# A change to a kernel

A Trainium2 kernel in raw Bass. Each change is traced through the code before it is run; then its result is given, and at the end why.

## The inputs

From the reference program:

~~~python
D_MODEL = 1024
BATCH = 1
SEQ = 1024
DEPTH = 1
DEC_BATCH = 8
DEC_SEQ = 4
PAST_LEN = 8192
PAGE_SIZE = 128
MIX_WIDTH = D_MODEL
CONV_CH = MIX_WIDTH // 2
CONV_K = 3
N_HEADS = 4
V_HEAD = (MIX_WIDTH - CONV_CH) // N_HEADS
QK_HEAD = V_HEAD // 2
ROT_DIM = QK_HEAD // 4
ROPE_THETA = 500000.0
D_FF = -(-8 * D_MODEL // (3 * 256)) * 256
Q_BLOCK = 128
N_MOD = 6
ALPHA = (2.0 * DEPTH) ** 0.25
BETA = (8.0 * DEPTH) ** -0.25
LN_EPS = 1e-5
SPLITS = (CONV_CH, CONV_CH, CONV_CH, N_HEADS * 2 * QK_HEAD, N_HEADS * 2 * QK_HEAD, N_HEADS * V_HEAD)
SPLIT_IDX = tuple(int(i) for i in np.cumsum(SPLITS)[:-1])
IN_WIDTH = sum(SPLITS)
kernel_name = 'hybrid_shortconv_diffattn_step'
~~~

The reference program's inputs, by name, type and shape:

~~~text
x_prompt: float32 [1, 1024, 1024]
x_sample: float32 [8, 4, 1024]
c_prompt: float32 [1, 1024]
c_sample: float32 [8, 1024]
cache_k: float32 [1, 640, 128, 4, 128]
cache_v: float32 [1, 640, 128, 4, 128]
state_conv: float32 [1, 8, 2, 512]
page_table: int32 [8, 64]
w_ada: float32 [1, 1024, 6144]
b_ada: float32 [1, 6144]
w_in: float32 [1, 1024, 3072]
conv_w: float32 [1, 3, 512]
lambda_q1: float32 [1, 64]
lambda_k1: float32 [1, 64]
lambda_q2: float32 [1, 64]
lambda_k2: float32 [1, 64]
subln_g: float32 [1, 128]
w_out: float32 [1, 1024, 1024]
ln1_g: float32 [1, 1024]
ln1_b: float32 [1, 1024]
w_gate: float32 [1, 1024, 2816]
w_up: float32 [1, 1024, 2816]
w_down: float32 [1, 2816, 1024]
ln2_g: float32 [1, 1024]
ln2_b: float32 [1, 1024]
~~~

## The kernel

This version passes the check below. Parts that the changes do not touch are left out, as marked.

~~~python
import math
from contextlib import ExitStack, contextmanager
import numpy as np
import concourse.bass as bass
from concourse import mybir
F32 = mybir.dt.float32
F32R = mybir.dt.float32r
I32 = mybir.dt.int32
ALU = mybir.AluOpType
ACT = mybir.ActivationFunctionType
AX_X = mybir.AxisListType.X
ds = bass.ds
P = 128
QUAD = 32
BANK = 512
ROPE_THETA = 500000.0
LN_EPS = 1e-5
MASKED = -1.0e30
class Shapes:
    def __init__(self, s):
        self.T, self.D = s["x_prompt"][1:]
        self.B, self.S = s["x_sample"][:2]
# ... lines 23 to 73 left out
def build(nc, z, io, const_at, n_const):
    T, D, B, S, H, HD, F = z.T, z.D, z.B, z.S, z.H, z.HD, z.F
    KC, NT, CH, NCH, NF, BS, AW, CC = z.KC, z.NT, z.CH, z.NCH, z.NF, z.BS, z.AW, z.CC
    QK = HD // 2
    SCORE_SCALE = QK ** -0.5
    WB = 256
    FT = WB // P
    GP, RING = 4, 4
    REVS = z.PAGES // (GP * RING)
    NEW0 = z.PAGES * QUAD
    SC = NEW0 + QUAD
    assert z.MODS * D // BANK == 2 * z.MODS
    NG = F // WB
    NB_IN, NB_OUT = z.IN // WB, D // WB
    lam_init = 0.8 - 0.6 * math.exp(-0.3 * 0)
    with ExitStack() as ctx:
        base = [16512]
        def place(name, shape, dt, at):
            return nc.alloc_sbuf_tensor_at(name, shape, dt, offset=at)
        def keep(name, shape, dt=F32):
            n = int(np.prod(shape[1:])) * 4
            at = base[0]
            base[0] += -(-n // 32) * 32
            return place(name, shape, dt, at)
        class Area:
            def __init__(self, at):
                self.at = at
            def __call__(self, name, shape, dt=F32):
                n = int(np.prod(shape[1:])) * 4
                t = place(name, shape, dt, self.at)
                self.at += -(-n // 32) * 32
                return t
        psum = ctx.enter_context(nc.psum_tensor("psum", [P, 8, BANK], F32))
        def sem(name):
            return ctx.enter_context(nc.semaphore(name))
        consts_at = base[0]
        consts = keep("consts", [P, n_const])
        C = lambda name: consts[:, const_at[name][0]:const_at[name][1]]
        ident = C("ident")
# ... lines 113 to 123 left out
        NEG_LAM, COEF = small[:, 6:7], small[:, 8:9]
# ... lines 125 to 202 left out
        h_s = place("h_s", [QUAD, WB], F32, y_s_at + 4 * WB)
        h_t_s_at = ar.at
        h_t_s = ar("h_t_s", [P, NF, QUAD])
# ... lines 206 to 224 left out
        q_store = nc.dram_tensor("q_store", (T, AW), F32, kind="Internal").ap()
        y_conv_store = nc.dram_tensor("y_conv_store", (CC, T), F32, kind="Internal").ap()
        u_ext = nc.dram_tensor("u_ext", (B, S + 2, CC), F32, kind="Internal").ap()
        h_store = nc.dram_tensor("h_store", (F, T), F32, kind="Internal").ap()
# ... lines 229 to 241 left out
        dve_step = sem("dve_step")
        consts_in, c_in, vectors_in, bias_in = sem("consts_in"), sem("c_in"), sem("vectors_in"), sem("bias_in")
        bias_zeroed, silu_zeroed, c_turned, silu_ready = (
            sem("bias_zeroed"), sem("silu_zeroed"), sem("c_turned"), sem("silu_ready"))
# ... lines 246 to 255 left out
        s_done, s_quads_free, s_folded, s_fold_free = (
            sem("s_done"), sem("s_quads_free"), sem("s_folded"), sem("s_fold_free"))
# ... lines 258 to 261 left out
            sem("s_conv_ready"), sem("s_roped"), sem("s_stored"), sem("u_ext_in"))
        q_wide_ready, q_all_done, q_all_kept = sem("q_wide_ready"), sem("q_all_done"), sem("q_all_kept")
        conv_s_in, v_in_rows, qk_in = sem("conv_s_in"), sem("v_in_rows"), sem("qk_in")
        y_conv_kept, y_conv_in, k_rows_turned, k_t_ready = (
            sem("y_conv_kept"), sem("y_conv_in"), sem("k_rows_turned"), sem("k_t_ready"))
        rows_turned, head_ready = sem("rows_turned"), sem("head_ready")
        scores_done, neg_max, score_banks_free = sem("scores_done"), sem("neg_max"), sem("score_banks_free")
        a_ready, a_turned, a_t_ready = sem("a_ready"), sem("a_turned"), sem("a_t_ready")
        pv_done, o_free = sem("pv_done"), sem("o_free")
        k_in = [sem(f"k_in{g}") for g in range(RING)]
        v_in = [sem(f"v_in{g}") for g in range(RING)]
        pages_in = sem("pages_in")
        k_free, v_free, scored, s_bank_free = sem("k_free"), sem("v_free"), sem("scored"), sem("s_bank_free")
        q_ready, new_scored, max_ready, max_turned = (
            sem("q_ready"), sem("new_scored"), sem("max_ready"), sem("max_turned"))
        max_spread, max_back, negmax_ready, exp_done = (
            sem("max_spread"), sem("max_back"), sem("negmax_ready"), sem("exp_done"))
        p_turned, p_by_act, p_by_dve = sem("p_turned"), sem("p_by_act"), sem("p_by_dve")
        o_scaled_ready, o_t_done, o_t_kept = (
            sem("o_scaled_ready"), sem("o_t_done"), sem("o_t_kept"))
        sq_ready, sq_root, o_normed, o_turned, o_hi_done, o_banks_free = (
            sem("sq_ready"), sem("sq_root"), sem("o_normed"), sem("o_turned"), sem("o_hi_done"), sem("o_banks_free"))
        ys_ready, o_aggregated = sem("ys_ready"), sem("o_aggregated")
        os_sq, os_mean, os_root, ys_turned = sem("os_sq"), sem("os_mean"), sem("os_root"), sem("ys_turned")
        y_hi_done, y_lo_done = sem("y_hi_done"), sem("y_lo_done")
        x1_in, ln_in, var_ready, root_ready, norm_ready, x1_ready, x1_scaled, moments_in, x1_odd_ready, xs_normed = (
            sem("x1_in"), sem("ln_in"), sem("var_ready"), sem("root_ready"), sem("norm_ready"), sem("x1_ready"),
            sem("x1_scaled"), sem("moments_in"), sem("x1_odd_ready"), sem("xs_normed"))
        gate_free, up_free, gs_taken, hs_ready, hs_turned, us_taken = (
            sem("gate_free"), sem("up_free"), sem("gs_taken"), sem("hs_ready"), sem("hs_turned"), sem("us_taken"))
        h_stored, x1_times_g = sem("h_stored"), sem("x1_times_g")
        h_in = [sem(f"h_in{j}") for j in range(NF // 2)]
        d_in = [sem(f"d_in{j}") for j in range(4)]
        d_hi_done, d_split, d_used, down_done, down_free = (
            sem("d_hi_done"), sem("d_split"), sem("d_used"), sem("down_done"), sem("down_free"))
        down_quads_in, down_folded, down_s_free = sem("down_quads_in"), sem("down_folded"), sem("down_s_free")
        y_ready, y_pool_ready, y_stored = sem("y_ready"), sem("y_pool_ready"), sem("y_stored")
        TILES = ([i for i in range(NT) if i % 4 in (0, 3)], [i for i in range(NT) if i % 4 in (1, 2)])
        assert 2 * H == B and NT == 2 * REVS and RING == 4 and REVS <= 4
        MISC, ROWS, OUT = 4, 5, 7
        down_bank = lambda par, pair: 0 if pair == DB - 1 else (1, 5)[par] + pair
        POOL_TILES = range(1, NT, 3)
        TPC = CH // P
        UNITS = NCH * KC
        PAIRS = NF // 2
        TB = min(4, NT)
        DB = NT // 2
        MIX0, FF0 = NB_IN, NB_IN + NB_OUT
        PART_ORDER = (0, 1, 3, 4, 2, 5)
        cols_of = "cchhbb"
        in_cols = [2 * CC, 2 * CC + WB, 0, WB, CC, CC + WB] + [3 * CC + WB * j for j in range(6)]
        def stage_end(eng, n):
            eng.drain().then_inc(stage_done, 1)
            eng.wait_ge(stage_done, 4 * n)
        def chain(eng, steps):
            count = [0, 0]
            def link(ins):
                count[1] += 1
                ins.then_inc(steps, 1)
                eng.wait_ge(steps, count[0] + count[1])
            @contextmanager
            def loop(turns, links):
                first = count[0] + count[1]
                with eng.Fori(0, turns) as i:
                    count[0], count[1] = first + i * links, 0
                    yield i
                    assert count[1] == links, (count[1], links)
                count[0], count[1] = first + turns * links, 0
            return link, loop
        def regroup(copy, j):
            got = psum[QUAD * j:QUAD * (j + 1), 0:REVS, :].rearrange("p r n -> p (r n)").rearrange(
                "p (g h a q) -> p g h a q", h=H, a=4, q=8)
            to = p_t[:].rearrange("p (g j) (h q) -> p g j h q", j=4, q=8)
            for a in range(4):
                last = copy(to[QUAD * a:QUAD * (a + 1), :, j], got[:, :, :, a, :])
            return last
        def rope(x1_, x2_, cos, sin, tmp, link, done):
            v = nc.vector
            v.tensor_tensor(tmp[0], x1_, cos, ALU.mult)
            v.tensor_tensor(tmp[1], x2_, sin, ALU.mult)
            v.tensor_tensor(tmp[2], x2_, cos, ALU.mult)
            link(v.tensor_tensor(tmp[3], x1_, sin, ALU.mult))
            v.tensor_tensor(x1_, tmp[0], tmp[1], ALU.subtract)
            v.tensor_tensor(x2_, tmp[2], tmp[3], ALU.add).then_inc(done, 1)
        block = ctx.enter_context(nc.Block())
        def load_pages(eng, par):
            def group(pages, ring, landed, free, b, r, g):
                for j in range(GP):
                    page = eng.value_load(page_row[0:1, ds((b * REVS + r) * (RING * GP) + (g * GP + j), 1)],
                                          min_val=0, max_val=z.POOL - 1)
                    if j == 0:
                        eng.wait_ge(free, (b * REVS + r) * RING + g + 1)
                    eng.dma_start(ring[:, g, j, :], pages[ds(page, 1)].rearrange("o p d -> p (o d)")
                                  ).then_inc(landed[g], 16)
            keys, values = (k_pages, k_ring, k_in, k_free), (v_pages, v_ring, v_in, v_free)
            with eng.Fori(0, REVS) as r:
                for g in range(par, RING, 2):
                    group(*keys, 0, r, g)
# ... lines 360 to 367 left out
        def fetch_head(eng, h):
            for rows, src in ((k_rows, k_out), (q_rows, q_store)):
                eng.dma_start(rows[:], src[:, ds(h * HD, HD)].rearrange("(t p) n -> p t n", p=P)).then_inc(qk_in, 16)
        @block.sync
        def _(sp):
            sp.dma_start(consts[:], io["consts"]).then_inc(consts_in, 16)
            sp.dma_start(c_rows[0:1, :], io["c_prompt"]).then_inc(c_in, 16)
            sp.dma_start(c_rows[1:1 + B, :], io["c_sample"]).then_inc(c_in, 16)
            def load_ada(s, n):
                sp.dma_start(ada_w[:, s], w_ada[:, :, ds(n * BANK, BANK)]).then_inc(ada_in[s], 16)
            load_ada(0, 2 * PART_ORDER[0])
            load_ada(1, 2 * PART_ORDER[0] + 1)
# ... lines 380 to 393 left out
            def load_w(n, w, col):
                if not isinstance(n, int) or n >= 2:
                    sp.wait_ge(s_folded, n - 1)
                s = n % 2
                sp.dma_start(w_raw[:, s], w[:, :, ds(col, WB)]).then_inc(w_in_sem[s], 16)
            for c in range(NCH):
                sp.dma_start(x_rows[:, c * TPC:(c + 1) * TPC, :], x_dram[c * CH:(c + 1) * CH, :].rearrange("(t p) d -> p t d", p=P)
# ... lines 401 to 405 left out
            def store_z(m):
                if m < 4:
                    sp.wait_ge(roped, m + 1)
                else:
                    sp.wait_ge(tm_free, TB + NT * (m + 1))
                to = (q_store, k_out, v_out)[m // 2]
                sp.dma_start(to[:, (m % 2) * WB:(m % 2 + 1) * WB].rearrange("(t p) n -> p t n", p=P),
                             z_rows[:, m % 2]).then_inc(z_stored[m % 2], 16)
            for n in range(2, NB_IN):
# ... lines 415 to 421 left out
                if n - 2 >= 6:
                    store_z(n - 8)
            sp.wait_ge(fm_free, 2 + 6 * FT)
            sp.dma_start(y_conv_store.rearrange("(f p) t -> p f t", p=P), y_conv[:]).then_inc(y_conv_kept, 16)
            store_z(4)
# ... lines 427 to 460 left out
            def load_ff(i, which):
                sp.wait_ge(s_folded, FF0 - 1 + which + 2 * i)
                sp.dma_start(w_raw[:, which], (w_gate, w_up)[which][:, :, ds(i * WB, WB)]).then_inc(w_in_sem[which], 16)
            sp.sem_inc(h_stored, 16)
            load_ff(0, 0)
            load_ff(0, 1)
            def store_h(i):
                sp.wait_ge(up_free, 2 + FT + i * FT)
                sp.dma_start(h_store[ds(i * WB, WB), :].rearrange("(f p) t -> p f t", p=P), h_out[:]).then_inc(h_stored, 16)
            with sp.Fori(0, NG - 1) as i:
                load_ff(i + 1, 0)
# ... lines 472 to 475 left out
            def load_d(nb, pp):
                if pp >= 4:
                    sp.wait_ge(d_used, nb * NF + 4 + 2 * (pp - 3))
                elif not isinstance(nb, int):
                    before = max(p for p in range(PAIRS) if p % 4 == pp)
                    sp.wait_ge(d_used, nb * NF - NF + 4 + 2 * (before + 1))
                sp.dma_start(d_raw[:, pp % 4], w_down[:, 2 * pp:2 * pp + 2, ds(nb * WB, WB)]).then_inc(d_in[pp % 4], 16)
            h_view = h_store.rearrange("(k p) t -> p k t", p=P)
            sp.wait_ge(h_stored, 16 * NG)
            for pp in range(PAIRS):
                if pp == PAIRS - 1:
                    sp.wait_ge(h_stored, 16 * (NG + 1))
                sp.dma_start(h_all[:, 2 * pp:2 * pp + 2, :], h_view[:, 2 * pp:2 * pp + 2, :]).then_inc(h_in[pp], 16)
                load_d(0, pp)
# ... lines 490 to 532 left out
        def _(pe):
            mm, turn = nc.tensor.matmul, nc.tensor.transpose
            pe.wait_ge(consts_in, 16)
            pe.wait_ge(c_in, 32)
            for k in range(KC):
# ... lines 538 to 540 left out
            def ada_fold(i):
# ... lines 542 to 550 left out
                for who, rows in (("pick_prompt", P), ("pick_sample", QUAD)):
                    for j in range(D // BANK):
                        pe.wait_ge(gates_kept, 1 + len(gate_folds))
                        mm(psum[0:rows, 5 + j, :], C(who), ada_out[:, part * D + j * BANK:part * D + (j + 1) * BANK],
                           start=True, stop=True).then_inc(gates_done, 1)
                        gate_folds.append(1)
            gate_folds = []
# ... lines 558 to 570 left out
            def turn_unit(rows, u, c, k):
                pe.wait_ge(x_banks_free, u + 1)
                for t in range(TPC):
                    last = turn(psum[:, u % 4, t * P:(t + 1) * P], rows[:, c * TPC + t, k * P:(k + 1) * P], ident)
                last.then_inc(x_turned, 1)
# ... lines 576 to 579 left out
            def turn_sample():
                for k in range(KC):
                    last = turn(psum[:, 4, k * QUAD:(k + 1) * QUAD], xs_rows[:, k * P:(k + 1) * P], ident[0:QUAD, 0:QUAD])
                last.then_inc(xs_turned, 1)
# ... lines 584 to 587 left out
            def sample_product(n, s):
                pe.wait_ge(w_lo_done, n + 1)
                pe.wait_ge(s_quads_free, n + 1)
                for k in range(KC):
                    q = QUAD * (k % 4)
                    last = mm(psum[q:q + QUAD, 4 + s, 0:WB], x_t_s[:, k, :], w_raw[:, s, k, :],
                              start=k < 4, stop=k >= KC - 4)
                last.then_inc(s_done, 1)
            def sample_fold(n, s, free, value):
                pe.wait_ge(s_quads_free, n + 3)
                pe.wait_ge(free, value)
                mm(psum[0:QUAD, 6 + s, 0:WB], C("quad_fold"), s_quads[:, s, :],
                   start=True, stop=True).then_inc(s_folded, 1)
            PARTS = ((w_hi, x_hi), (w_hi, x_lo), (w_lo, x_hi))
            def by_feature(s, ft):
                for k in range(KC):
                    for j, (w, x) in enumerate(PARTS):
                        for c in range(NCH):
                            last = mm(psum[:, 2 * ft + c, 0:CH], w[:, s, k, ft * P:(ft + 1) * P], x[:, k, c * CH:(c + 1) * CH],
                                      start=k == 0 and j == 0, stop=k == KC - 1 and j == 2)
                return last
            def by_token(s, t):
                for k in range(KC):
                    for j, (w, x) in enumerate(PARTS):
                        last = mm(psum[:, t % TB, 0:WB], x[:, k, t * P:(t + 1) * P], w[:, s, k, :],
                                  start=k == 0 and j == 0, stop=k == KC - 1 and j == 2)
                return last
            with pe.Fori(0, 3) as i:
                for s in range(2):
                    n = 2 * i + s
                    sample_product(n, s)
                    for ft in range(FT):
                        pe.wait_ge(fm_free, FT * n + ft + 1)
                        by_feature(s, ft).then_inc(fm_done, 1)
                    sample_fold(n, s, s_fold_free, n + 1)
            def token_blocks(first, count, tm_before):
                with pe.Fori(0, count // 2) as i:
                    for s in range(2):
                        n = first + 2 * i + s
                        sample_product(n, s)
                        for t in range(NT):
                            pe.wait_ge(tm_free, tm_before + (2 * i + s) * NT + t + 1)
                            by_token(s, t).then_inc(tm_done, 1)
                        sample_fold(n, s, s_fold_free, n + 1)
            pe.wait_ge(fm_free, 2 + 6 * FT)
            token_blocks(6, 6, 0)
            pe.wait_ge(q_wide_ready, 1)
# ... lines 635 to 640 left out
            def turn_head_keys(h):
                pe.wait_ge(qk_in, 32 * h + 32)
                pe.wait_ge(a_t_ready, h * NT + 1)
                for t in range(NT):
                    last = turn(psum[:, ROWS + t // 4, (t % 4) * P:(t % 4 + 1) * P], k_rows[:, t, :], ident)
                last.then_inc(k_rows_turned, 1)
            def turn_head_queries(h):
                pe.wait_ge(k_t_ready, h + 1)
                for t in range(NT):
                    last = turn(psum[:, ROWS + t // 4, (t % 4) * P:(t % 4 + 1) * P], q_rows[:, t, :], ident)
                last.then_inc(rows_turned, 1)
            def scores(n, i, c):
                pe.wait_ge(score_banks_free, 2 * n + c + 1)
                pe.wait_ge(a_t_ready, n + 1)
                for k0 in range(0, (i + 1) * P, BANK):
                    w = min(BANK, (i + 1) * P - k0)
                    last = mm(psum[:, ROWS + k0 // BANK, 0:w], q_zero[:, c, i * P:(i + 1) * P], k_t[:, k0:k0 + w],
                              start=True, stop=True)
                last.then_inc(scores_done, 1)
            def turn_rows(n, i):
                pe.wait_ge(a_ready, n + 2)
                for j in range(i + 1):
                    last = turn(psum[:, ROWS + j // 4, (j % 4) * P:(j % 4 + 1) * P], a_rows[:, j * P:(j + 1) * P], ident)
                last.then_inc(a_turned, 1)
            def weigh_rows(h, n, i):
                pe.wait_ge(a_t_ready, n + 2)
                pe.wait_ge(o_free, n + 1)
                for j in range(i + 1):
                    last = mm(psum[:, OUT, 0:P], a_t[:, j * P:(j + 1) * P],
                              v_rows[:, j, ds(h * HD, HD)], start=j == 0, stop=j == i)
                last.then_inc(pv_done, 1)
            def new_keys(b):
                pe.wait_ge(q_ready, b + 1)
                for h in range(H):
                    for d in range(4):
                        last = mm(psum[QUAD * h:QUAD * (h + 1), MISC, 416:416 + QUAD], q_blocks[:, h, d, :],
                                  k_new_t[:, h * HD + d * QUAD:h * HD + (d + 1) * QUAD], start=d == 0, stop=d == 3)
                last.then_inc(new_scored, 1)
            def key_group(b, r, g):
                n = (b * REVS + r) * RING + g
                pe.wait_ge(k_free, RING + 1 + n)
                pe.wait_ge(s_bank_free, n + 1)
                for h in range(H):
                    for d in range(4):
                        last = mm(psum[QUAD * h:QUAD * (h + 1), g % 2, 0:GP * QUAD], q_blocks[:, h, d, :],
                                  k_turned[:, g % 2, :, h * HD + d * QUAD:h * HD + (d + 1) * QUAD],
                                  start=d == 0, stop=d == 3)
                last.then_inc(scored, 1)
            def value_group(b, r, g, stop):
                pe.wait_ge(v_in[g], (b * REVS + r + 1) * (16 * GP))
                for j in range(GP):
                    for h in range(H):
                        last = mm(psum[QUAD * h:QUAD * (h + 1), 2, 0:P], p_t[:, (r * RING + g) * GP + j, :],
                                  v_ring[:, g, j, h * HD:(h + 1) * HD], start=False, stop=stop and j == GP - 1)
                last.then_inc(v_free, 1)
            def softmax(b, h=None):
                pe.wait_ge(max_ready, b + 1)
                pe.wait_ge(o_t_kept, b + 1)
                turn(psum[0:1, MISC, 0:P], dec[:, 0:1], ident).then_inc(max_turned, 1)
                pe.wait_ge(max_spread, b + 1)
                mm(psum[:, MISC, 256:257], max_row[0:1, 1, :], ident[0:1, 0:1], start=True, stop=True).then_inc(max_back, 1)
                if h is not None:
                    turn_head_keys(h)
# ... lines 704 to 710 left out
                mm(psum[:, MISC, 384:384 + REVS + 1], C("head_fold"), dec[:, 2:3 + REVS], start=True, stop=True)
                turn(psum[0:QUAD, MISC, P:2 * P], s_rows[:, NEW0:SC], ident).then_inc(p_turned, 1)
                pe.wait_ge(p_by_act, b + 1)
                pe.wait_ge(p_by_dve, b + 1)
                for h in range(H):
                    mm(psum[QUAD * h:QUAD * (h + 1), 2, 0:P], p_new[:], v_new[:, h * HD:(h + 1) * HD], start=True, stop=False)
            def by_query(b):
                pe.wait_ge(o_scaled_ready, b + 1)
                mm(psum[:, MISC, 448:448 + H * S], o_scaled[:], C("own_head"), start=True, stop=True).then_inc(o_t_done, 1)
            def step(b, h, half, first=False):
                if first:
                    turn_head_keys(h)
                    turn_head_queries(h)
# ... lines 724 to 729 left out
                for r in range(REVS):
                    n, i = b * REVS + r, TILES[half][r]
                    for g in range(RING):
# ... lines 733 to 736 left out
                        key_group(b, r, g)
                        if not first:
                            value_group(b - 1, r, g, (r, g) == (REVS - 1, RING - 1))
                    weigh_rows(h, n, i)
                if not first:
                    by_query(b - 1)
            step(0, 0, 0, first=True)
            with pe.Fori(0, H - 1) as i:
                step(2 * i + 1, i, 1)
                step(2 * i + 2, i + 1, 0)
            step(B - 1, H - 1, 1)
            softmax(B - 1)
            for r in range(REVS):
                for g in range(RING):
                    value_group(B - 1, r, g, (r, g) == (REVS - 1, RING - 1))
            by_query(B - 1)
            stage_end(pe, 3)
            for t in range(NT):
                pe.wait_ge(o_normed, t + 1)
                if t >= 4:
                    pe.wait_ge(o_banks_free, t - 3)
                for h in range(H):
                    last = turn(psum[:, t % 4, h * P:(h + 1) * P], o_rows[:, t, h * HD:(h + 1) * HD], ident)
                last.then_inc(o_turned, 1)
            pe.wait_ge(os_sq, 1)
            mm(psum[:, 4, 0:B * H * S], C("mean"), o_t_sq[:], start=True, stop=True).then_inc(os_mean, 1)
            for k in range(CC // P):
                last = turn(psum[:, 5, k * QUAD:(k + 1) * QUAD], y_s[:, k * P:(k + 1) * P], ident[0:QUAD, 0:QUAD])
            last.then_inc(ys_turned, 1)
            pe.wait_ge(o_banks_free, NT)
            pe.wait_ge(y_lo_done, 1)
            pe.wait_ge(ys_ready, 1)
            token_blocks(MIX0, NB_OUT, 6 * NT)
            for c in range(NCH):
                pe.wait_ge(x1_ready, (c + 1) * TPC // 2)
                pe.wait_ge(x1_odd_ready, (c + 1) * TPC // 2)
                for k in range(KC):
                    turn_unit(x1, UNITS + c * KC + k, c, k)
            pe.wait_ge(xs_normed, 1)
            turn_sample()
            pe.wait_ge(x_split, 2 + 2 * UNITS)
            pe.wait_ge(xs_ready, 2)
            with pe.Fori(0, NG) as i:
                for s in range(2):
                    n = FF0 + 2 * i + s
                    sample_product(n, s)
                    for ft in range(FT):
                        if s == 0:
                            pe.wait_ge(up_free, i * FT + ft + 1)
                        else:
                            pe.wait_ge(gate_free, i * FT + ft + 1)
                        by_feature(s, ft).then_inc(fm_done, 1)
                    sample_fold(n, s, (gs_taken, us_taken)[s], i + 1)
                pe.wait_ge(consts_in, 16)
                pe.wait_ge(hs_ready, i + 1)
                for ft in range(FT):
                    last = turn(psum[:, 7, WB + ft * QUAD:WB + (ft + 1) * QUAD], h_s[:, ft * P:(ft + 1) * P], ident[0:QUAD, 0:QUAD])
                last.then_inc(hs_turned, 1)
            stage_end(pe, 4)
            with pe.Fori(0, D // WB // 2) as i:
                for par in range(2):
                    nb = 2 * i + par
                    for k in range(NF):
                        pe.wait_ge(d_split, nb * NF + (k + 3))
                        s = (par * NF + k) % 4
                        for t in range(NT):
                            pair = t // 2
                            if k == 0 and t % 2 == 0:
                                pe.wait_ge(down_free, nb * DB + (DB + 1 if pair == DB - 1 else pair + 2))
                            for j, (x, w) in enumerate(((h_hi, d_hi), (h_hi, d_lo), (h_lo, d_hi))):
                                last = mm(psum[:, down_bank(par, pair), (t % 2) * WB:(t % 2 + 1) * WB],
                                          x[:, s, t * P:(t + 1) * P], w[:, s, :],
                                          start=k == 0 and j == 0 and t % 2 == 0, stop=k == NF - 1 and j == 2,
                                          skip_group_check=True)
                        if k == 0:
                            pe.wait_ge(down_quads_in, nb + 1)
                        q = QUAD * (k % 4)
                        last = mm(psum[q:q + QUAD, 4, 0:WB], h_t_s[:, k, :], d_raw[:, (k // 2) % 4, k % 2, :],
                                  start=k < 4, stop=k >= NF - 4)
                        last.then_inc(d_used, 1)
            pe.wait_ge(down_quads_in, 1 + D // WB)
            pe.wait_ge(down_free, 2 * DB + DB * (D // WB - 1))
            for j in range(D // BANK):
                last = mm(psum[0:QUAD, 1 + j, :], C("quad_fold"), down_quads[:, j * BANK:(j + 1) * BANK], start=True, stop=True)
            last.then_inc(down_folded, 1)
        @block.scalar
        def _(act):
            go, copy = nc.scalar.activation, nc.scalar.copy
# ... lines 825 to 838 left out
            def modulate(u, c, k, x, shift, scale):
                act.wait_ge(x_turned, u + 1)
                act.wait_ge(x_split, u + 1)
                go(x[:, u % 2, :], psum[:, u % 4, 0:CH], ACT.Identity, bias=mod_t[:, shift, k, 0:1],
                   scale=mod_t[:, scale, k, 0:1]).then_inc(x_banks_free, 1)
# ... lines 844 to 846 left out
            def w_high(n, s, fills):
                act.wait_ge(w_in_sem[s], 16 * fills)
                if not isinstance(n, int) or n >= 2:
                    act.wait_ge(s_folded, n - 1)
                copy(w_hi[:, s], w_raw[:, s]).then_inc(w_hi_done, 1)
            w_high(0, 0, 1)
            for n in range(NB_IN):
                if n + 1 < NB_IN:
                    w_high(n + 1, (n + 1) % 2, (n + 1) // 2 + 1)
                if n >= 6:
                    m = n - 6
                    if m == 0:
                        act.wait_ge(fm_free, 2 + 6 * FT)
                        act.wait_ge(conv_stored, 16 * (CC // P))
                    if m >= 2:
# ... lines 862 to 876 left out
            def exps(n, i, c):
                act.wait_ge(neg_max, 2 * n + c + 1)
                act.wait_ge(a_ready, n + 1)
                w = (i + 1) * P
                go(e_rows[:, c, 0:w], psum[:, ROWS:ROWS + 2, :].rearrange("p c n -> p (c n)")[:, 0:w], ACT.Exp,
                   bias=soft[:, 2 + c:3 + c], accum_out=soft[:, 4 + c:5 + c]).then_inc(score_banks_free, 1)
            def keep_turned(n, i):
                act.wait_ge(a_turned, n + 2)
                act.wait_ge(pv_done, n + 1)
                w = (i + 1) * P
                copy(a_t[:, 0:w], psum[:, ROWS:ROWS + 2, :].rearrange("p c n -> p (c n)")[:, 0:w]).then_inc(a_t_ready, 1)
            def take_scores(b, r, g):
                n = (b * REVS + r) * RING + g
                act.wait_ge(scored, 3 + n)
                copy(s_rows[:, (r * RING + g) * (GP * QUAD):(r * RING + g + 1) * (GP * QUAD)], psum[:, g % 2, 0:GP * QUAD]
                     ).then_inc(s_bank_free, 1)
            def softmax(b):
                act.wait_ge(negmax_ready, b + 1)
                for r in range(REVS + 1):
                    part = s_rows[:, r * BANK:(r + 1) * BANK] if r < REVS else s_rows[:, NEW0:SC]
                    go(part, part, ACT.Exp, bias=dec[:, 1:2], accum_out=dec[:, 2 + r:3 + r]).then_inc(exp_done, 1)
                act.wait_ge(p_turned, b + 1)
                for j in range(0, 2):
                    last = regroup(copy, j)
                last.then_inc(p_by_act, 1)
            def keep_output(b):
                act.wait_ge(o_t_done, b + 1)
                copy(o_t_all[:, ds(b, 1), :], psum[:, MISC, 448:448 + H * S].rearrange("p (o n) -> p o n", o=1)).then_inc(o_t_kept, 1)
            def step(b, h, half, first=False):
                if not first:
                    softmax(b - 1)
# ... lines 908 to 938 left out
            FILLS = NB_IN // 2
            for j in range(NB_OUT - 1):
                w_high(MIX0 + j + 1, (j + 1) % 2, FILLS + (j + 1) // 2 + 1)
            def roots(count):
                act.wait_ge(var_ready, count)
                var = rstd[:, 0:2 * NT].rearrange("p (t j) -> p t j", j=2)[:, :, 1]
                go(var, var, ACT.Sqrt, bias=eps_col[:])
                var = rstd[0:QUAD, 2 * NT + 1:2 * NT + 2]
                go(var, var, ACT.Sqrt, bias=eps_col[0:QUAD]).then_inc(root_ready, 1)
            def normalise(t, x, done):
                rows = x.shape[0]
                go(x, x, ACT.Identity, bias=rstd[0:rows, 48 + t:49 + t], scale=rstd[0:rows, 32 + t:33 + t]).then_inc(done, 1)
# ... lines 951 to 960 left out
            FILLS = (NB_IN + NB_OUT) // 2
            def gate_up(i, more):
                w_high(FF0 + 1 + 2 * i, 1, FILLS + 1 + i)
                act.wait_ge(x_split, 2 + 2 * UNITS)
                act.wait_ge(h_stored, 16 * i + 16)
                for ft in range(FT):
                    act.wait_ge(fm_done, 6 * FT + 2 * FT * i + ft + 1)
                    go(h_out[:, ft, :], psum[:, 2 * ft:2 * ft + NCH, 0:CH].rearrange("p c n -> p (c n)"), ACT.Silu).then_inc(gate_free, 1)
                act.wait_ge(s_folded, FF0 + 1 + 2 * i)
                act.wait_ge(us_taken, i + 1)
                go(gate_act_s[:], psum[0:QUAD, 6, 0:WB], ACT.Silu).then_inc(gs_taken, 1)
                if more:
                    w_high(FF0 + 2 + 2 * i, 0, FILLS + 2 + i)
# ... lines 974 to 996 left out
        def _(dve):
# ... lines 998 to 1013 left out
            link(v.tensor_scalar(NEG_LAM, small[:, 5:6], -lam_init, None, ALU.add))
            dve.wait_ge(consts_in, 16)
            link(v.tensor_scalar(small[:, 7:8], C("comp1"), NEG_LAM, None, ALU.mult))
            link(v.tensor_tensor(COEF, small[:, 7:8], C("comp0"), ALU.add))
# ... lines 1018 to 1039 left out
            def split(u, c, k, x):
                at = slice(c * CH, (c + 1) * CH)
                dve.wait_ge(x_banks_free, u + 5)
                v.tensor_copy(x_hi[:, k, at], x[:, u % 2, :]).then_inc(x_hi_done, 1)
                dve.wait_ge(x_hi_done, u + 1)
                v.tensor_tensor(x_lo[:, k, at], x[:, u % 2, :], x_hi[:, k, at], ALU.subtract).then_inc(x_split, 1)
            def modulate_sample(shift, scale):
                per_token = lambda m: mod_t[:, m, :, 1:1 + B].unsqueeze(3).to_broadcast([P, KC, B, S])
                out = x_t_s[:].rearrange("p k (b t) -> p k b t", t=S)
                link(v.tensor_tensor(out, psum[:, 4, 0:KC * QUAD].rearrange("p (k b t) -> p k b t", b=B, t=S), per_token(scale), ALU.mult))
                v.tensor_tensor(out, out, per_token(shift), ALU.add).then_inc(xs_ready, 1)
# ... lines 1051 to 1057 left out
            def w_low(n, s):
                dve.wait_ge(w_hi_done, n + 1)
                v.tensor_tensor(w_lo[:, s], w_raw[:, s], w_hi[:, s], ALU.subtract).then_inc(w_lo_done, 1)
            def take_quads(n, s):
                dve.wait_ge(s_done, n + 1)
                v.tensor_copy(s_quads[:, s, :], psum[:, 4 + s, 0:WB]).then_inc(s_quads_free, 1)
            w_low(0, 0)
            for n in range(NB_IN):
# ... lines 1066 to 1069 left out
                for ft in range(FT):
                    if n >= 6:
                        break
                    f = (n % 2) * FT + ft
                    dve.wait_ge(fm_done, FT * n + ft + 1)
                    got = psum[:, 2 * ft:2 * ft + NCH, 0:CH].rearrange("p c n -> p (c n)")
                    u = u_conv[:, f, 2:2 + T]
# ... lines 1077 to 1079 left out
                    elif cols_of[n] == "h":
                        v.tensor_tensor(u, got, u, ALU.mult).then_inc(fm_free, 1)
                        dve.wait_ge(fm_free, 3 + FT * n + ft)
                        link(v.tensor_scalar(y, u_conv[:, f, 0:T], conv_w_t[:, 0, f:f + 1], None, ALU.mult))
                        link(v.scalar_tensor_tensor(y, u_conv[:, f, 1:1 + T], conv_w_t[:, 1, f:f + 1], y, ALU.mult, ALU.add))
# ... lines 1085 to 1130 left out
            def maxima(n, i, c):
                w = (i + 1) * P
                dve.wait_ge(scores_done, 2 * n + c + 1)
                diag = psum[:, ROWS + i // 4, (i % 4) * P:(i % 4 + 1) * P]
                link(v.tensor_tensor(diag, diag, C("causal"), ALU.add))
                link(v.tensor_reduce(soft[:, c:c + 1], psum[:, ROWS:ROWS + 2, :].rearrange("p c n -> p (c n)")[:, 0:w], AX_X, ALU.max))
                v.tensor_scalar(soft[:, 2 + c:3 + c], soft[:, c:c + 1], -1.0, None, ALU.mult).then_inc(neg_max, 1)
            def combine(n, i):
                w = (i + 1) * P
                dve.wait_ge(score_banks_free, 2 * n + 3)
                link(v.reciprocal(soft[:, 6:8], soft[:, 4:6]))
                link(v.tensor_scalar(soft[:, 7:8], soft[:, 7:8], NEG_LAM, None, ALU.mult))
                dve.wait_ge(a_turned, n + 1)
                link(v.tensor_scalar(a_rows[:, 0:w], e_rows[:, 0, 0:w], soft[:, 6:7], None, ALU.mult))
                v.scalar_tensor_tensor(a_rows[:, 0:w], e_rows[:, 1, 0:w], soft[:, 7:8], a_rows[:, 0:w], ALU.mult, ALU.add
                                       ).then_inc(a_ready, 1)
            def take_rows(h, n, i):
                dve.wait_ge(pv_done, n + 2)
                v.bn_stats(o_stats[:, ds((i * H + h) * 6, 6)], psum[:, OUT, 0:P])
                v.tensor_copy(o_rows[:, i, ds(h * HD, HD)], psum[:, OUT, 0:P]).then_inc(o_free, 1)
            q_rows_of = q_all[:].rearrange("p (h d) n -> p h d n", d=4)
            def head_start(h):
                both = psum[:, ROWS:ROWS + -(-T // BANK), 0:CH]
                dve.wait_ge(k_rows_turned, h + 1)
                v.tensor_copy(k_t[:], both.rearrange("p c n -> p (c n)")).then_inc(k_t_ready, 1)
                dve.wait_ge(rows_turned, h + 1)
                for c in range(2):
                    r = slice(c * QK, (c + 1) * QK)
                    last = v.tensor_scalar(q_zero[r, c, :], both[r].rearrange("p c n -> p (c n)"), SCORE_SCALE, None, ALU.mult)
                last.then_inc(head_ready, 1)
            def queries(b):
                dve.wait_ge(scored, 2 + b * (REVS * RING))
                for a in range(4):
                    for c in range(2):
                        r = slice(QUAD * a, QUAD * (a + 1))
                        last = v.tensor_copy(q_blocks[r, :, 2 * c:2 * c + 2, a * 8 + c * S:a * 8 + (c + 1) * S],
                                             q_rows_of[r, :, 2 * c:2 * c + 2, ds(b * S, S)])
                last.then_inc(q_ready, 1)
                dve.wait_ge(new_scored, b + 1)
                v.tensor_tensor(s_rows[:, NEW0:SC].rearrange("p (o n) -> p o n", o=1), psum[:, MISC, 416:416 + QUAD].rearrange("p (o n) -> p o n", o=1),
                                C("new_mask").rearrange("p (b n) -> p b n", n=QUAD)[:, ds(b, 1), :], ALU.add)
            def turn_keys(b, r, g):
                n = (b * REVS + r) * RING + g
                dve.wait_ge(k_in[g], (b * REVS + r + 1) * (16 * GP))
                dve.wait_ge(scored, n + 1)
                v.transpose(k_turned[:, g % 2].rearrange("p j n -> p (j n)"), k_ring[:, g].rearrange("p j n -> p (j n)")
                            ).then_inc(k_free, 1)
            def turn_maxima(b, r):
                dve.wait_ge(s_bank_free, 2 + (b * REVS + r + 1) * RING)
                return v.tensor_reduce(dec[:, 8 + r:9 + r], s_rows[:, r * BANK:(r + 1) * BANK if r < REVS - 1 else SC], AX_X, ALU.max)
# ... lines 1181 to 1201 left out
            def scale_output(b):
                dve.wait_ge(v_free, RING + (b + 1) * (REVS * RING))
                v.tensor_scalar(o_scaled[:], psum[:, 2, 0:P], dec[:, 14:15], None, ALU.mult).then_inc(o_scaled_ready, 1)
            def step(b, h, half, first=False):
                if first:
                    head_start(h)
# ... lines 1208 to 1262 left out
            def residual(x, got, gate, tmp, free, t, j):
                ins = v.tensor_tensor(tmp, got, gate, ALU.mult)
                ins.then_inc(free[0], 1)
                dve.wait_ge(free[0], free[1])
                link(v.scalar_tensor_tensor(x, x, z.ALPHA, tmp, ALU.mult, ALU.add))
                rows = x.shape[0]
                for i in range(x.shape[1] if len(x.shape) == 3 else 1):
                    at = (t + i) * 6 * NB_OUT + 6 * j
                    v.bn_stats(stats[0:rows, ds(at, 6)], x[:, i, :] if len(x.shape) == 3 else x)
            dve.wait_ge(x1_in, 16)
            dve.wait_ge(y_lo_done, 1)
# ... lines 1274 to 1284 left out
                residual(xs_rows[:, cols], psum[0:QUAD, 6 + s, 0:WB], gate_s[:, 0, cols], row_tmp[0:QUAD, 1, :],
                         (s_fold_free, 3 + n), NT, j)
            def moments(count):
                dve.drain().then_inc(moments_in, 1)
                dve.wait_ge(moments_in, count)
                for t in range(NT + 1):
                    rows = P if t < NT else QUAD
                    v.bn_aggr(rstd[0:rows, 2 * t:2 * t + 2], stats[0:rows, 6 * NB_OUT * t:6 * NB_OUT * (t + 1)])
                dve.drain().then_inc(var_ready, 1)
                dve.wait_ge(root_ready, count)
                pairs = rstd[:, 0:2 * NT].rearrange("p (t j) -> p t j", j=2)
                link(v.reciprocal(rstd[:, 32:32 + NT], pairs[:, :, 1]))
                link(v.reciprocal(rstd[0:QUAD, 32 + NT:33 + NT], rstd[0:QUAD, 2 * NT + 1:2 * NT + 2]))
                link(v.scalar_tensor_tensor(rstd[:, 48:48 + NT], pairs[:, :, 0], -1.0, rstd[:, 32:32 + NT], ALU.mult, ALU.mult))
                v.scalar_tensor_tensor(rstd[0:QUAD, 48 + NT:49 + NT], rstd[0:QUAD, 2 * NT:2 * NT + 1], -1.0,
                                       rstd[0:QUAD, 32 + NT:33 + NT], ALU.mult, ALU.mult).then_inc(norm_ready, 1)
            def normalise(t):
                return v.tensor_scalar(x1[:, t, :], x1[:, t, :], rstd[:, 2 * t:2 * t + 1], rstd[:, 32 + t:33 + t], ALU.subtract, ALU.mult)
            moments(1)
            for c in range(NCH):
                for t in range(c * TPC + 1, (c + 1) * TPC, 2):
                    normalise(t).then_inc(x1_odd_ready, 1)
                for k in range(KC):
                    split(UNITS + c * KC + k, c, k, x1_mod)
            dve.wait_ge(xs_turned, 2)
            modulate_sample(2, 3)
            dve.sem_inc(up_free, 2)
            dve.sem_inc(us_taken, 1)
            dve.sem_inc(gs_taken, 1)
            dve.wait_ge(w_lo_done, FF0 + 1)
            def gate_up(i, more):
                w_low(FF0 + 1 + 2 * i, 1)
                take_quads(FF0 + 2 * i, 0)
                if more:
                    w_low(FF0 + 2 + 2 * i, 0)
                take_quads(FF0 + 1 + 2 * i, 1)
                for ft in range(FT):
                    dve.wait_ge(fm_done, 6 * FT + 2 * FT * i + (FT + ft + 1))
                    dve.wait_ge(gate_free, FT * i + ft + 1)
                    h = h_out[:, ft, :]
                    v.tensor_tensor(h, psum[:, 2 * ft:2 * ft + NCH, 0:CH].rearrange("p c n -> p (c n)"), h, ALU.mult).then_inc(up_free, 1)
                dve.wait_ge(s_folded, FF0 + 2 + 2 * i)
                dve.wait_ge(gs_taken, i + 2)
                v.tensor_tensor(h_s[:], psum[0:QUAD, 7, 0:WB], gate_act_s[:], ALU.mult).then_inc(us_taken, 1)
                dve.wait_ge(us_taken, i + 2)
                dve.sem_inc(hs_ready, 1)
                dve.wait_ge(hs_turned, i + 1)
                v.tensor_copy(h_t_s[:, ds(FT * i, FT), :], psum[:, 7, WB:WB + FT * QUAD].rearrange("p (f n) -> p f n", n=QUAD))
            with dve.Fori(0, NG - 1) as i:
                gate_up(i, True)
            gate_up(NG - 1, False)
            stage_end(dve, 4)
            dve.wait_ge(h_stored, 16 * (NG + 1))
            dve.wait_ge(x1_scaled, NT + 1)
            dve.sem_inc(d_used, 4)
            dve.sem_inc(d_split, 2)
            dve.sem_inc(down_free, 2 * DB)
            dve.sem_inc(down_quads_in, 1)
            def take_pair(nb, turn):
                j = (DB - 1 + turn) % DB
                cols = slice(nb * WB, (nb + 1) * WB)
                got = psum[:, down_bank(nb % 2, j), 0:2 * WB].rearrange("p (t n) -> p t n", n=WB)
                gate = gate_p[:, 1, cols].unsqueeze(1).to_broadcast([P, 2, WB])
                residual(x1[:, 2 * j:2 * j + 2, cols], got, gate, down_tmp[:], (down_free, 2 * DB + nb * DB + turn + 1), 2 * j, nb)
            def take_quads_of(nb):
                dve.wait_ge(d_used, 4 + (nb + 1) * NF)
                v.tensor_copy(down_quads[:, nb * WB:(nb + 1) * WB], psum[:, 4, 0:WB]).then_inc(down_quads_in, 1)
            for nb in range(D // WB):
                for k in range(NF):
                    m, s = nb * NF + k, (nb * NF + k) % 4
                    dve.wait_ge(d_hi_done, m + 1)
                    v.tensor_tensor(h_lo[:, s, :], h_all[:, k, :], h_hi[:, s, :], ALU.subtract)
                    v.tensor_tensor(d_lo[:, s, :], d_raw[:, (k // 2) % 4, k % 2, :], d_hi[:, s, :], ALU.subtract).then_inc(d_split, 1)
                    if nb and k == 1:
                        take_quads_of(nb - 1)
                    if nb and k % 2 == 1 and k // 2 < min(DB, PAIRS):
                        take_pair(nb - 1, k // 2)
                for turn in range(PAIRS, DB if nb else 0):
                    take_pair(nb - 1, turn)
            take_quads_of(D // WB - 1)
            for turn in range(DB):
                take_pair(D // WB - 1, turn)
            dve.wait_ge(down_folded, 1)
            for nb in range(D // WB):
# ... lines 1369 to 1384 left out
_NAMES = ["x_prompt", "x_sample", "c_prompt", "c_sample", "cache_k", "cache_v", "state_conv", "page_table",
          "w_ada", "b_ada", "w_in", "conv_w", "lambda_q1", "lambda_k1", "lambda_q2", "lambda_k2", "subln_g",
          "w_out", "ln1_g", "ln1_b", "w_gate", "w_up", "w_down", "ln2_g", "ln2_b"]
def kernel(**inputs):
    import concourse.bacc as bacc
    from concourse.bass_utils import run_bass_kernel_spmd
    nc = bacc.Bacc("TRN2", target_bir_lowering=False, num_devices=1)
    arrays = {n: np.ascontiguousarray(inputs[n]) for n in _NAMES}
    z = Shapes({n: a.shape for n, a in arrays.items()})
    arrays["consts"], const_at = constants(z)
    io = {n: nc.dram_tensor(n, a.shape, mybir.dt.from_np(a.dtype), kind="ExternalInput").ap() for n, a in arrays.items()}
# ... lines 1396 to 1400 left out
    for n, shape in outs:
        io[n] = nc.dram_tensor(n, shape, F32, kind="ExternalOutput").ap()
# ... lines 1403 to 1406 left out
~~~

## The check

Each version is built for the chip and then run in the instruction-level simulator with its race detector on. The run must end, and the outputs must be finite and agree with the reference within bounds. A version can fail by a data race, a semaphore race, a deadlock, NaN or inf, wrong values, a read of memory that it has not written, or a refusal by the build. The simulator fills memory that was never written with NaN and refuses most reads of bytes that still belong to an earlier tile.

## Change 1, to the kernel above

~~~diff
--- before.py
+++ after.py
@@ -776,7 +776,13 @@
             turn_sample()
             pe.wait_ge(x_split, 2 + 2 * UNITS)
             pe.wait_ge(xs_ready, 2)
-            with pe.Fori(0, NG) as i:
+            def turn_sample_h(i):
+                pe.wait_ge(consts_in, 16)
+                pe.wait_ge(hs_ready, i + 1)
+                for ft in range(FT):
+                    last = turn(psum[:, 7, WB + ft * QUAD:WB + (ft + 1) * QUAD], h_s[:, ft * P:(ft + 1) * P], ident[0:QUAD, 0:QUAD])
+                last.then_inc(hs_turned, 1)
+            def gate_up(i, first):
                 for s in range(2):
                     n = FF0 + 2 * i + s
                     sample_product(n, s)
@@ -786,12 +792,13 @@
                         else:
                             pe.wait_ge(gate_free, i * FT + ft + 1)
                         by_feature(s, ft).then_inc(fm_done, 1)
+                        if (s, ft) == (0, 0) and not first:
+                            turn_sample_h(i - 1)
                     sample_fold(n, s, (gs_taken, us_taken)[s], i + 1)
-                pe.wait_ge(consts_in, 16)
-                pe.wait_ge(hs_ready, i + 1)
-                for ft in range(FT):
-                    last = turn(psum[:, 7, WB + ft * QUAD:WB + (ft + 1) * QUAD], h_s[:, ft * P:(ft + 1) * P], ident[0:QUAD, 0:QUAD])
-                last.then_inc(hs_turned, 1)
+            gate_up(0, True)
+            with pe.Fori(1, NG) as i:
+                gate_up(i, False)
+            turn_sample_h(NG - 1)
             stage_end(pe, 4)
             with pe.Fori(0, D // WB // 2) as i:
                 for par in range(2):
@@ -1312,12 +1319,17 @@
             dve.sem_inc(us_taken, 1)
             dve.sem_inc(gs_taken, 1)
             dve.wait_ge(w_lo_done, FF0 + 1)
-            def gate_up(i, more):
+            def keep_sample_h(i):
+                dve.wait_ge(hs_turned, i + 1)
+                v.tensor_copy(h_t_s[:, ds(FT * i, FT), :], psum[:, 7, WB:WB + FT * QUAD].rearrange("p (f n) -> p f n", n=QUAD))
+            def gate_up(i, more, first=False):
                 w_low(FF0 + 1 + 2 * i, 1)
                 take_quads(FF0 + 2 * i, 0)
                 if more:
                     w_low(FF0 + 2 + 2 * i, 0)
                 take_quads(FF0 + 1 + 2 * i, 1)
+                if not first:
+                    keep_sample_h(i - 1)
                 for ft in range(FT):
                     dve.wait_ge(fm_done, 6 * FT + 2 * FT * i + (FT + ft + 1))
                     dve.wait_ge(gate_free, FT * i + ft + 1)
@@ -1328,11 +1340,11 @@
                 v.tensor_tensor(h_s[:], psum[0:QUAD, 7, 0:WB], gate_act_s[:], ALU.mult).then_inc(us_taken, 1)
                 dve.wait_ge(us_taken, i + 2)
                 dve.sem_inc(hs_ready, 1)
-                dve.wait_ge(hs_turned, i + 1)
-                v.tensor_copy(h_t_s[:, ds(FT * i, FT), :], psum[:, 7, WB:WB + FT * QUAD].rearrange("p (f n) -> p f n", n=QUAD))
-            with dve.Fori(0, NG - 1) as i:
+            gate_up(0, True, first=True)
+            with dve.Fori(1, NG - 1) as i:
                 gate_up(i, True)
             gate_up(NG - 1, False)
+            keep_sample_h(NG - 1)
             stage_end(dve, 4)
             dve.wait_ge(h_stored, 16 * (NG + 1))
             dve.wait_ge(x1_scaled, NT + 1)
~~~

### Trace

1. The diff, hunk by hunk.
 - PE hunk 1: the inline sample turn becomes `turn_sample_h(i)`. It touches bank 7 columns 256 to 319, `h_s`, `hs_ready` and `hs_turned`. The loop body becomes `gate_up(i, first)`.
 - PE hunk 2: `turn_sample_h(i - 1)` now runs after the first `by_feature` of trip i. Trip 0 is peeled, `Fori(1, NG)` follows, and `turn_sample_h(NG - 1)` closes.
 - DVE hunk 1: `keep_sample_h(i)` holds the `hs_turned` wait and the copy from bank 7 to `h_t_s`. It is called with i - 1 after `take_quads(FF0 + 1 + 2 * i, 1)`.
 - DVE hunk 2: the wait and copy at the end of the trip are removed. Trip 0 is peeled, the loop is `Fori(1, NG - 1)`, and `keep_sample_h(NG - 1)` ends the stage.

2. Trip counts. F = 11 * 256 = 2816, WB = 256, so NG = 11 and FT = 2. PE runs 0, then 1 to 10. DVE runs 0, then 1 to 9, then 10. Turns and keeps each cover indices 0 to 10 once: 0 to 9 inside trips 1 to 10, and 10 after the loop. `NF` = 22 slots of `h_t_s` are filled, the last by `ds(20, 2)`. No slot is left unwritten before stage 4 ends.

3. Does the delayed turn starve a wait? In trip 1, `by_feature(0, 0)` waits `up_free` 3. The initial `sem_inc(up_free, 2)` plus the trip 0 multiply for ft 0 gives 3. The turn waits `hs_ready` 1, raised at the end of DVE trip 0. That needs `gs_taken` 2 and `s_folded` FF0 + 2, both met by trip 0 folds and the ACT Silu. None needs PE trip 1. In trip 6 the turn waits `hs_ready` 6, raised by DVE trip 5. In trip 10 it waits 10, and the tail waits 11.

4. The reverse direction: DVE trip i waits `hs_turned` i before its multiplies. PE raises that after `by_feature(0, 0)` of trip i, whose `up_free` value 2i + 1 came from trip i - 1. DVE also needs `w_low(FF0 + 2 + 2 * i, 0)` before the keep. ACT supplies that weight after `gs_taken`, which needs the fold of FF0 + 2i. That fold waits only the first `take_quads`, already passed, and old `gs_taken`. No cycle forms.

5. Is `h_s` overwritten before its turn reads it? The trip i write `v.tensor_tensor(h_s[:], ...)` follows `keep_sample_h(i - 1)`, which waits `hs_turned` i. PE raises that on the last turn of trip i - 1's `h_s`. TensorE matmuls complete in program order per the Trainium skill's TensorE page, so both turns are done. In the tail, no later write to `h_s` is printed. Closed.

6. Does the new turn overwrite bank 7 while DVE reads it? Turn i - 1 waits `hs_ready` i. DVE raises it after `dve.wait_ge(us_taken, i + 1)` in trip i - 1, attached to the product that reads columns 0 to 255. The keep of i - 2 stands earlier on the same strict FIFO queue. Both reads precede that increment. Closed by the `hs_ready` wait.

7. The opposite pairing: does anything hold PE's next write to bank 7 until the keep has read it? The next write is `sample_fold(FF0 + 2i + 1, 1, us_taken, i + 1)`, into `psum[0:QUAD, 7, 0:WB]`. The keep reads all 128 partitions of bank 7, columns 256 to 319. The bytes are disjoint, but bank 7 and quadrant 0 are common.
 The old code's order: the copy for i - 1 ended DVE trip i - 1. The fold in trip i waits `s_quads_free` n + 3, which `take_quads(FF0 + 1 + 2 * i, 1)` raises. That instruction stood after the copy in DVE order, so the fold followed the copy.

8. The values, with n = FF0 + 2i + 1. Products wait n + 1 and folds n + 3, so a fold waits for exactly its own `take_quads(n)`, given two initial credits. The seeding line is left out, but any fewer would stop the product for n = 0 and n = 1, whose `take_quads` comes after the product. In the new DVE order `take_quads(n)` precedes `keep_sample_h(i - 1)`. Its increment therefore no longer covers the copy.

9. Other waits PE meets between the turn and that fold, for i = 1:
 - `by_feature(0, 1)` waits `up_free` 4, from DVE trip 0.
 - The fold of FF0 + 2 waits `s_quads_free` from the first `take_quads` of trip 1 and `gs_taken` 2, from ACT trip 0.
 - `sample_product(FF0 + 3, 1)` waits `w_lo_done` FF0 + 4, raised by the first `w_low` of trip 1, before the keep.
 - `by_feature(1, ft)` waits `gate_free` 3 and 4. ACT raises these after `fm_done` and `h_stored` 32, the latter resting on `up_free` of trip 0.
 - The final fold waits `us_taken` 2: the initial 1 plus DVE trip 0.
 Nothing here comes from a DVE instruction after the keep. The keep carries no `then_inc`. Its first covering increment is `up_free` of trip 1, which PE waits for only in trip 2.

10. Could elapsed time close it? The fold trails `sample_product` by two `by_feature` calls of 48 matmuls each, and the small copy is queued right behind `take_quads`, so actual overlap is unlikely. Yet duration is not an order. The Trainium skill's PSUM page says to guard PSUM by bank and quadrant rather than address, and that a TensorE write meeting a VectorE read there raises `PSUM_COLLISION`. The pair stays unordered in every trip from 1 to 10.

11. Remaining places. The last keep waits `hs_turned` 11, and `stage_end(dve, 4)` drains before bank 7 is reused by the down product. Weight buffers are still guarded by `s_folded` n - 1 in `w_high`, unaffected. `s_quads` is rewritten only after `s_done`, which follows the older fold on PE. The turn's operands and shapes are those of the removed block, and the copy still reads one PSUM input into SBUF.

12. Ranking: deadlock, stale `h_s` and missing slots each close. What stands is the bank 7 pair, `sample_fold(..., 1, us_taken, i + 1)` against `keep_sample_h(i - 1)`, unordered since `take_quads` moved ahead of the copy. Values would likely come out right, as bytes are disjoint. The forecast is a reported PSUM bank conflict at trip 1; the doubt is whether the detector judges by order or by time.

Verdict before the run: it fails with a data race (chance of passing: 27 in 100).

### Result

The version failed with a data race.

~~~text
PsumBankConflict: PSUM bank conflict (core 0): PE WRITE(psum) and the earlier DVE READ(psum) both use PSUM bank 7, partitions 0-31, and nothing orders them: the earlier instruction is DVE instruction #1172 and engine PE is only synchronized with DVE instructions through #1171.
Prior Instruction I-11936 : DVE TensorCopy out=[dt.float32@h_t_s_116_set:R[DVE_tmp_11945][[704, 128], [1, 64]]] in=[dt.float32@psum_set+3840:[[4096, 128], [1, 64]]] 
Current Instruction I-7246 :  PE Matmult wait:S[us_taken]>=R[PE_tmp_7128] out=[dt.float32@psum_set+3584:[[4096, 32], [1, 256]]] in=[dt.float32@s_quads_80_set+256:[[512, 128], [1, 256]], dt.float32@consts_49_set+128:[[1122, 128], [1, 32]]] start_tensor_calc=True stop_tensor_calc=True tile_size=(128, 32) tile_position=(0, 0)  update:S[s_folded]++1
~~~

## Trying a fix

Steps 7 to 9 found this fault: the bank 7 read is `keep_sample_h`, DVE #1172; #1171 is likely its preceding `take_quads(FF0 + 1 + 2 * i, 1)`, whose `s_quads_free` increment releases the fold. The keep must come before that increment, as before the change.

~~~diff
--- before.py
+++ after.py
@@ -1328,7 +1328,7 @@
                 if more:
                     w_low(FF0 + 2 + 2 * i, 0)
-                take_quads(FF0 + 1 + 2 * i, 1)
                 if not first:
                     keep_sample_h(i - 1)
+                take_quads(FF0 + 1 + 2 * i, 1)
                 for ft in range(FT):
                     dve.wait_ge(fm_done, 6 * FT + 2 * FT * i + (FT + ft + 1))
~~~

The odd `take_quads` again follows the copy, so `s_quads_free` n + 3 covers it before the bank 7 fold. The new risk is a deadlock on `hs_turned` i. PE raises that before `sample_product(FF0 + 2 * i + 1, 1)`, whose `s_done` the moved `take_quads` needs anyway, so no cycle forms. All counts stay the same. The remaining doubt is a second conflict hidden behind the first. Chance of passing: 93 in 100.

The patched version passed the check.

The pass confirms that the copy's place in front of the odd `take_quads` supplies the missing order; nothing was run on a chip. The patch cures the fault with existing semaphores and keeps the deferred turn. It gives up one thing: the odd `take_quads`, and the fold behind it, now wait for the copy in program order. That cover rests on two initial credits of `s_quads_free`, whose seeding line is left out. An increment on the copy to a semaphore of its own, which PE waits for before the odd fold, would also order the pair.

## Why change 1 failed

Bank and quadrant decide the case, not bytes, by the message and the Trainium skill's PSUM page. Before the change the copy ended the previous DVE trip, so the `s_quads_free` increment of the odd `take_quads`, for which PE's bank 7 fold waits, stood after it and covered it.

On a chip (not run) the page gives `PSUM_COLLISION` and wrong read data if the two overlap; a `take_quads` that finishes late would start the fold beside the copy.

The trace in hindsight. The forecast was right. Steps 7 to 9 decided it: the shared bank and quadrant, the `s_quads_free` credit that no longer covers the copy, and the lack of any other wait. The patched version restores that cover.

Step 8 has a false reason: "any fewer would stop the product for n = 0 and n = 1". With one credit the product for n = 0 passes its wait for 1 and `take_quads(0, 0)` makes 2; it is the fold for n = 0, waiting for 3, that stops. Two credits are still the least that work. The seeding line is left out, so that step rested partly on inference.

The failing run settles step 12's doubt: the detector reports missing order.

To carry over. When a copy out of PSUM is moved later on its engine, find the increment that used to follow it and that the next access by another engine to the same bank and quadrant waits for; if the copy now stands behind that increment and no other wait covers it, the order is lost even where the columns are disjoint.
